# A change to a kernel

A Trainium2 kernel in Tile. Each change is traced through the code before it is run; then its result is given, and at the end why.

## The inputs

From the reference program:

~~~python
D_MODEL = 1024
BATCH = 1
SEQ = 2048
DEPTH = 1
D_MIX = D_MODEL
GLA_WIDTH = D_MIX // 2
GLA_HEADS = 4
GLA_DK = GLA_WIDTH // 2 // GLA_HEADS
GLA_DV = GLA_WIDTH // GLA_HEADS
GLA_RANK = 16
GLA_TAU = 16.0
GLA_CHUNK = 64
DSA_WIDTH = D_MIX - GLA_WIDTH
DSA_HEADS = 8
DSA_DH = DSA_WIDTH // DSA_HEADS
DSA_PATTERN = ((128, 1), (512, 4), (2048, 16))
DSA_BLOCK = 128
REL_BUCKETS = 32
REL_MAX_DIST = 2048
D_FF = 4 * D_MODEL
EPS = 1e-6
NEG = -1e30
IN_SPLITS = (
    GLA_HEADS * GLA_DK,
    GLA_HEADS * GLA_DK,
    GLA_WIDTH,
    GLA_WIDTH,
    GLA_RANK,
    DSA_WIDTH,
    DSA_WIDTH,
    DSA_WIDTH,
)
D_IN = sum(IN_SPLITS)
kernel_name = "hymba_gla_dilated_swa_block"
_drawn_inputs = setup_inputs
def setup_inputs(seed: int = 0) -> dict:
    key = jax.random.key(seed)
    ks = jax.random.split(key, 16)
    f32 = jnp.float32
    nrm = lambda k, shape, scale: jax.random.normal(k, shape, f32) * scale
    return {
        "x": jax.random.normal(ks[0], (BATCH, SEQ, D_MODEL), f32),
        "attn_norm_g": 1.0 + nrm(ks[1], (DEPTH, D_MODEL), 0.02),
        "w_in": nrm(ks[2], (DEPTH, D_MODEL, D_IN), D_MODEL ** -0.5),
        "gla_gate_w2": nrm(ks[3], (DEPTH, GLA_RANK, GLA_HEADS * GLA_DK), GLA_RANK ** -0.5),
        "gla_gate_b": nrm(ks[4], (DEPTH, GLA_HEADS * GLA_DK), 0.1),
        "gla_norm_g": 1.0 + nrm(ks[5], (DEPTH, GLA_WIDTH), 0.02),
        "rel_bias": nrm(ks[6], (REL_BUCKETS, DSA_HEADS), 0.1),
        "w_out": nrm(ks[7], (DEPTH, D_MIX, D_MODEL), D_MIX ** -0.5),
        "mlp_norm_g": 1.0 + nrm(ks[8], (DEPTH, D_MODEL), 0.02),
        "w_ff1": nrm(ks[9], (DEPTH, D_MODEL, D_FF), D_MODEL ** -0.5),
        "w_ff2": nrm(ks[10], (DEPTH, D_FF, D_MODEL), D_FF ** -0.5),
        "final_norm_g": 1.0 + nrm(ks[11], (D_MODEL,), 0.02),
    }
def setup_inputs(seed=0):
    import zlib
    import numpy as np
    out = dict(_drawn_inputs(seed))
    spreads = {}
    factors = {'attn_norm_g': 2.97,
     'gla_gate_b': 3.05,
     'gla_norm_g': 6.558,
     'rel_bias': 6.869,
     'mlp_norm_g': 10.689,
     'final_norm_g': 7.989}
    for name, (base, spread) in spreads.items():
        noise = np.random.default_rng([zlib.crc32(name.encode()), seed]).standard_normal(out[name].shape)
        drawn = base * np.exp(spread * noise) if base else spread * noise
        out[name] = __import__('jax').numpy.asarray(drawn.astype(out[name].dtype))
    for name, factor in factors.items():
        out[name] = (out[name] * factor).astype(out[name].dtype)
    return out
~~~

## The kernel

This version passes the check below. Parts that the changes do not touch are left out, as marked.

~~~python
import math
from contextlib import ExitStack
import numpy as np
import concourse.bass as bass
import concourse.tile as tile
from concourse import mybir
from concourse.masks import make_identity
F32 = mybir.dt.float32
FR = mybir.dt.float32r
I32 = mybir.dt.int32
AF = mybir.ActivationFunctionType
OP = mybir.AluOpType
AX = mybir.AxisListType
S = 2048
D = 1024
NT = S // 128
HT = NT // 2
CH = D // 128
FF = 4096
EPS = 1e-6
BIG = 3e38
NEG = 1e30
GQ, GK, GV, GR, DQ, DK, DV = 0, 256, 512, 1024, 1552, 2064, 2576
DIL = (1, 4, 16)
SLOT = 2112
W1AT = 12
AHEAD, LAG = 3, 2
OTHER = [7, 9, 10, 11, 12, 13] + [14 * k + n for k in (1, 2, 3) for n in (0, 6, 10, 11, 12, 13)]
G0, GE = 8, 56
RELOAD = (10, 11, 12)
BANKS = {"a": 2, "c": 3, "d": 2, "o": 1}
def emit(tc, a, stop=99):
    nc = tc.nc
    V, A, G, T, SP = nc.vector, nc.scalar, nc.gpsimd, nc.tensor, nc.sync
    es = ExitStack()
    const = es.enter_context(tc.tile_pool(name="const", bufs=1))
    up = es.enter_context(tc.tile_pool(name="up", bufs=1))
    psum = es.enter_context(tc.tile_pool(name="psum", bufs=1, space=bass.MemoryType.PSUM))
    dram = es.enter_context(tc.tile_pool(name="dram", bufs=1, space=bass.MemoryType.DRAM))
    def ps(tag):
        return psum.tile([128, 512], F32, name="ps_" + tag, tag=tag, bufs=BANKS[tag])
    def slot(name, dt=F32, n=SLOT):
        return up.tile([128, SLOT], dt, name=name, tag="u", bufs=25)[:, :n]
    def view(t, shape):
        n = int(np.prod(shape))
        names = "abcd"[:len(shape)]
        return t[:, :n].rearrange(f"p ({' '.join(names)}) -> p {' '.join(names)}", **dict(zip(names, shape)))
    def bcast_row(ap, n):
        return bass.AP(tensor=ap.tensor, offset=ap.offset, ap=[[0, 128], [1, n]])
    def mm3(out, sh, sl, mh, ml, first, last):
        T.matmul(out, sh, mh, start=first, stop=False)
        T.matmul(out, sl, mh, start=False, stop=False)
        T.matmul(out, sh, ml, start=False, stop=last)
    def token_rows(ap, c, row, width=D):
        return bass.AP(tensor=ap.tensor, offset=ap.offset + c * 128 * row,
                       ap=[[row, 16], [16 * row, 8], [1, width]])
    A.preload_act_table_set("natural_log_exp_and_others")
    ident = const.tile([128, 128], F32, name="ident")
    make_identity(nc, ident)
    perm = const.tile([128, 128], F32, name="perm")
# ... lines 61 to 63 left out
    pair = const.tile([128, 2], F32, name="pair")
# ... lines 65 to 67 left out
    stats = const.tile([128, 48], F32, name="stats")
    stat_at = [0]
    def stat(n=1):
        if stat_at[0] + n > 48:
            stat_at[0] = 0
        s = stats[:, stat_at[0]:stat_at[0] + n]
        stat_at[0] += n
        return s
    def rstd_of(ssq, width, n=1, bias=eps):
        r = stat(n)
        A.activation(r, ssq, AF.Ln, bias=bias, scale=1.0 / width)
        A.activation(r, r, AF.Exp, scale=-0.5)
        return r
    def normed(src, dst, g):
        ss = stat()
        A.activation(dst, src, AF.Square, accum_out=ss)
        r = rstd_of(ss, D)
        V.scalar_tensor_tensor(dst, src, r, g, op0=OP.mult, op1=OP.mult)
    def split_transposed(src, dst, tags="cd"):
        for q in range(2):
            pv = view(ps(tags[q]), (4, 128))
            for k in range(4):
                T.transpose(pv[:, k, :], src[:, (4 * q + k) * 128:(4 * q + k + 1) * 128], ident)
            oh, ol = dst(q)
            A.activation(oh, pv, AF.Copy)
            V.tensor_tensor(ol, pv, oh.bitcast(F32), op=OP.subtract)
    def T_slots(name, n):
        return [[[view(slot(f"{name}{b}{q}{i}", FR), (4, 512)) for i in range(2)] for q in range(2)] for b in range(n)]
    def T_of(m, t):
        return lambda q: [m[t // 4][q][i][:, :, t % 4 * 128:t % 4 * 128 + 128] for i in range(2)]
    def T_at(m, c, b, cols=slice(0, 512)):
        return [m[b][c // 4][i][:, c % 4, cols] for i in range(2)]
    def log_sigmoid(e, p):
        A.activation(e, p, AF.Abs)
        A.activation(e, e, AF.Exp, scale=-1.0)
        A.activation(e, e, AF.Ln, bias=1.0)
        V.scalar_tensor_tensor(e, p, 0.0, e, op0=OP.min, op1=OP.subtract)
    gqD = dram.tile([2, 128, S], F32, name="gqD")
    gkD = dram.tile([2, 128, S], F32, name="gkD")
    gvD = dram.tile([S, 512], F32, name="gvD")
    srD = dram.tile([S, 512], F32, name="srD")
    glD = dram.tile([S, 256], F32, name="glD")
    qD = [dram.tile([128, 2, S], F32, name=f"qD{p}") for p in range(4)]
    kD = [dram.tile([128, 2, S], F32, name=f"kD{p}") for p in range(4)]
    vD = dram.tile([S, 512], F32, name="vD")
    vN = dram.tile([S, 512], F32, name="vN")
    boD = [[dram.tile([S, 132], F32, name=f"boD{p}_{b}") for b in range(2)] for p in range(4)]
    mixD = dram.tile([S, D], F32, name="mixD")
    hD = dram.tile([S, D], F32, name="hD")
    hTD = dram.tile([2, 7, 128, 4, 512], F32, name="hTD")
    actD = dram.tile([7, 2, FF // 256, 128, 512], F32, name="actD")
    tD = dram.tile([2, FF // 256, 128, 512], F32, name="tD")
    rowD = dram.tile([8, 3, 384], F32, name="rowD")
    rbD = [dram.tile([8, 128, 384], F32, name=f"rbD{d}") for d in range(3)]
    x2 = a["x"].rearrange("o s d -> (o s) d")
    misc = slot("misc")
    gB, gnB, w2b = misc[:, :D], misc[:, D:D + 512], misc[:17, D + 512:D + 768]
    gTs = [misc[:17, D + 768 + 128 * i:D + 896 + 128 * i] for i in range(2)]
    GP = 1056
    xp, bp, acc = slot("xp"), slot("bp"), [slot("acc") for _ in range(3)]
    CX, c11, c12, c21, c22, last = [t[:, GP * q:GP * q + GP] for t in acc for q in range(2)]
    stg_ring = view(last, (4, 264))
    stg_at = [0]
    def stage():
        stg_at[0] = (stg_at[0] + 1) % 4
        return stg_ring[:, stg_at[0]]
    groups = [("dv", DV, 256), ("gr", GR, 264), ("dq", DQ, 128), ("dk", DK, 128), ("dq", DQ + 256, 128),
              ("dk", DK + 256, 128), ("gq", GQ, 128), ("gk", GK, 128), ("gv", GV, 256)]
    NG = len(groups)
    scales = {"dq": -0.125, "gq": 0.125}
    order = (1, 2, 5, 6, 3, 4, 7)
    jobs = [(g, j) for g in range(2 * NG) for j in order]
    w_in = a["w_in"].rearrange("o (c p) n -> p (o c) n", p=128)
    raws = [view(slot("wraw"), (2, 4, 264)) for _ in range(2)]
    combs = [slot("wcomb", FR) for _ in range(3)]
    TF = {j: [slot(f"tb{j}", FR) for _ in range(2 if j < 7 else 1)] for j in order}
    xt = slot("xt")
    TB = {j: [view(t, (4, 512)) for t in TF[j]] for j in order}
    xs = [t[:, D * q:D * q + D] for t in (xp, bp) for q in range(2)] + [c21[:, :D], last[:, :D]]
    xs += [xt[:, D * q:D * q + D] for q in range(2)]
    nTD = dram.tile([7, 128, 4, 512], F32, name="nTD")
    def load_w(g, n, k):
        if g < 2 * NG:
            _, c0, w = groups[g % NG]
            SP.dma_start(raws[n][:, k, :, :w], w_in[:, 4 * k:4 * k + 4, c0 + n * w:c0 + n * w + w])
    def comb(at, w):
        t = view(combs[at % 3], (2, 4, max(w, 256)))
        return [t[:, q, :, :w] for q in range(2)]
    def prep(at):
        if at >= len(jobs):
            return
        g, j = jobs[at]
        kind, _, w = groups[g % NG]
        (a11, a12), (a21, a22) = [[raws[n][:, k, :, :w] for k in range(2)] for n in range(2)]
        hi, lo = comb(at, w)
        src = {1: a11, 2: a12, 5: a21, 6: a21, 3: a12, 4: a22, 7: a21}[j]
        sc = scales.get(kind, 1.0)
        A.activation(hi, src, AF.Copy, scale=sc)
        if sc == 1.0:
            V.tensor_tensor(lo, src, hi.bitcast(F32), op=OP.subtract)
        else:
            V.scalar_tensor_tensor(lo, src, sc, hi.bitcast(F32), op0=OP.mult, op1=OP.subtract)
        if j == 2 and g:
            V.tensor_tensor(a21, a21, a22, op=OP.add)
        if j == 5:
            V.tensor_tensor(a21, a21, a11, op=OP.subtract)
            load_w(g + 1, 0, 0)
            V.tensor_tensor(a12, a12, a21, op=OP.subtract)
        if j == 6:
            V.tensor_tensor(a21, a22, a21, op=OP.subtract)
        if j == 3:
            load_w(g + 1, 0, 1)
        if j == 4:
            load_w(g + 1, 1, 1)
        if j == 7:
            load_w(g + 1, 1, 0)
    def gate(glow, t):
        gT = gTs[t % 2]
        V.memset(gT, 1.0)
        pt = ps("d")
        T.transpose(pt[:16, :128], glow, ident)
        V.tensor_copy(gT[:16], pt[:16, :128])
        pg = ps("d")[:, :256]
        T.matmul(pg, gT, w2b, start=True, stop=True)
        e = stage()[:, :256]
        log_sigmoid(e, pg)
        SP.dma_start(glD[t * 128:t * 128 + 128], e)
    def outputs(g):
        return (c11, (c12, c22)[g % 2], c21, (c22, c12)[g % 2])
    def finish(g, n, k, i):
        kind, c0, w = groups[g % NG]
        tb = 2 * (g // NG) + k
        c = outputs(g)[2 * n + k]
        if w == 128:
            tk = slice(512 * tb, 512 * tb + 512)
            if kind in ("gq", "gk"):
                SP.dma_start((gqD if kind == "gq" else gkD)[n, :, tk], c[:, :512])
                return
            pr = (c0 - (DQ if kind == "dq" else DK)) // 128 + n
            hi = c[:, 512:1024].bitcast(FR)
            A.activation(hi, c[:, :512], AF.Copy)
            V.tensor_tensor(c[:, :512], c[:, :512], hi.bitcast(F32), op=OP.subtract)
            SP.dma_start((qD if kind == "dq" else kD)[pr][:, :, tk], view(c, (2, 512)))
            return
        t = 4 * tb + i
        tk = slice(t * 128, t * 128 + 128)
        s = c[:, i * w:i * w + w]
        if kind == "gr":
            j = n * w
            m = min(w, 512 - j)
            sg = stage()[:, :m]
            log_sigmoid(sg, s[:, :m])
            A.activation(sg, sg, AF.Exp)
            V.tensor_tensor(s[:, :m], sg, s[:, :m], op=OP.mult)
            G.tensor_tensor(s[:, :m], s[:, :m], gnB[:, j:j + m], op=OP.mult)
            SP.dma_start(srD[tk, j:j + m], s[:, :m])
            if m < w:
                gate(s[:, m:w], t)
            return
        j = n * w
        if kind == "dv":
            SP.dma_start(token_rows(vN[:, j:], t, 512, w), s)
        if i == 3:
            SP.dma_start((vD if kind == "dv" else gvD)[512 * tb:512 * tb + 512, j:j + w].rearrange("(i p) n -> p i n", i=4),
                         c[:, :4 * w].rearrange("p (i n) -> p i n", i=4))
    banks, held = [0], {}
    def product(at, i):
        g, j = jobs[at]
        kind, _, w = groups[g % NG]
        two = w == 256
        e = i % 2 if two else 0
        if e == 0:
            held[j, i] = ps("acao"[banks[0] % 4])
            banks[0] += 1
        p = held[j, i - e]
        B, W = TB[j], comb(at, w)
        n = w
        if w == 128:
            n = 512
            for c in range(4):
                mm3(p, W[0][:, c], W[1][:, c], B[0][:, c], B[1][:, c], c == 0, c == 3)
        else:
            q = p[:, e * w:e * w + w]
            tk = slice(i * 128, i * 128 + 128)
            for c in range(4):
                mm3(q, B[0][:, c, tk], B[1][:, c, tk], W[0][:, c], W[1][:, c], c == 0, c == 3)
        def rest():
            if two and e == 0:
                return
            m = n * (1 + e)
            X, c11, c12, c21, c22 = [v[:, (i - e) * n:(i - e) * n + m] for v in (CX, *outputs(g))]
            q = p[:, :m]
            if kind == "dq":
                q, ix, i11, i12, i21, i22 = [v.rearrange(f"p (c {o}) -> p c r i", c=4, i=8) for v, o in
                                             ((q, "r i"), *((v, "i r") for v in (X, c11, c12, c21, c22)))]
            else:
                ix, i11, i12, i21, i22 = X, c11, c12, c21, c22
            def done(*which):
                for t in range(i - e, i + 1):
                    for n, k in which:
                        finish(g, n, k, t)
            if j == 1:
                A.activation(ix, q, AF.Copy)
            elif j == 2:
                V.tensor_tensor(i11, q, ix, op=OP.add)
                done((0, 0))
            elif j == 5:
                A.activation(i22, q, AF.Copy)
            elif j == 6:
                V.tensor_tensor(ix, q, ix, op=OP.add)
                V.tensor_tensor(c12, X, c22, op=OP.add)
            elif j == 3:
                V.tensor_tensor(i12, q, i12, op=OP.add)
                done((0, 1))
            elif j == 4:
                A.activation(i21, q, AF.Copy)
            else:
                V.tensor_tensor(ix, q, ix, op=OP.add)
                V.tensor_tensor(c21, c21, X, op=OP.add)
                V.tensor_tensor(c22, c22, X, op=OP.add)
                done((1, 1), (1, 0))
        return rest
    def bias_rows():
        rb, oh, rbo = xp[:33, :8], view(xp[:33, 8:], (3, 384)), view(bp[:8], (3, 384))
        SP.dma_start(rb[:32], a["rel_bias"])
        V.memset(rb[32:33], NEG)
        V.tensor_scalar(rb[:32], rb[:32], -1.0, None, op0=OP.mult)
        SP.dma_start(oh, a["c_onehot"])
        for d in range(3):
            p = ps("o")
            T.matmul(p[:8, :384], rb, oh[:, d], start=True, stop=True)
            V.tensor_copy(rbo[:, d], p[:8, :384])
        SP.dma_start(rowD, rbo)
    def spread_bias(d, h):
        row = rowD[h:, d]
        tc.keep_in_program_order(
            SP.dma_start(rbD[d][h:h + 2].rearrange("h p n -> p h n"),
                         bass.AP(tensor=row.tensor, offset=row.offset, ap=[[0, 128], [3 * 384, 2], [1, 384]])))
    def split(hi, lo, src):
        A.activation(hi, src, AF.Copy)
        V.tensor_tensor(lo, src, hi.bitcast(F32), op=OP.subtract)
    def x_load(t, dst):
        SP.dma_start(dst, x2[t * 128:t * 128 + 128])
    X = {}
    def x_stat(t):
        ss = stat()
        A.activation(TF[4][0][:, :D], xs[t], AF.Square, accum_out=ss)
        r, X[t] = stat(), stat()
        V.tensor_scalar(r, ss, 1.0 / D, EPS, op0=OP.mult, op1=OP.add)
        G.tensor_tensor(X[t], r, mhalf, op=OP.pow)
    def x_scale(t):
        for cs in (slice(0, 512), slice(512, D)) if t == 0 else (slice(0, D),):
            V.scalar_tensor_tensor(xs[t][:, cs], xs[t][:, cs], X[t], gB[:, cs], op0=OP.mult, op1=OP.mult)
    def transposed(xt, last=None, pin=False, by=ident):
        out = []
        for q in range(2):
            pv = view(ps("cd"[q]), (4, 128))
            for k in range(4):
                of = xt[:, (4 * q + k) * 128:(4 * q + k + 1) * 128]
                ins = T.transpose(pv[:, k, :], last if last is not None and 4 * q + k == 7 else of, by)
                if pin and q + k == 0:
                    tc.keep_in_program_order(ins)
            out.append(pv)
        return out
    def parts(j, i):
        return [v[:, :, i * 128:i * 128 + 128] for v in TB[j]]
    def kept(t, pv):
        for q in range(2):
            A.activation(view(xs[t][:, 512 * q:], (4, 128)), pv[q], AF.Copy)
    def first_half(t, pv):
        i = t % 4
        b11, b21 = [view(xs[i][:, 512 * q:], (4, 128)) for q in range(2)]
        if t < 4:
            split(*parts(1, i), pv[0])
            split(*parts(2, i), pv[1])
            return
        t1, t2 = [view(xs[t][:, 512 * q:], (4, 128)) for q in range(2)]
        V.tensor_tensor(t1, pv[0], b11, op=OP.subtract)
        V.tensor_tensor(t2, pv[1], t1, op=OP.subtract)
        split(*parts(5, i), t1)
        split(*parts(6, i), t2)
        split(*parts(3, i), pv[1])
    def sixth_sum(i):
        b21, t2 = [view(xs[k][:, 512:], (4, 128)) for k in (i, i + 4)]
        V.tensor_tensor(b21, b21, t2, op=OP.subtract)
        split(*parts(4, i), b21)
    def last_sums(i):
        b11, t2 = view(xs[i], (4, 128)), view(xs[i + 4][:, 512:], (4, 128))
        V.tensor_tensor(b11, t2, b11, op=OP.subtract)
        if i == 3:
            TF[7].append(left[0])
            TB[7].append(view(TF[7][1], (4, 512)))
    def second_half():
        b = [view(bp[:, 512 * q:], (4, 128)) for q in range(4)]
        for i in range(4):
            for k in range(2):
                x_load(8 + 4 * k + i, xp[:, D * k:D * k + D])
            yield
            for k in range(2):
                xt = xp[:, D * k:D * k + D]
                ss = stat()
                tc.keep_in_program_order(A.activation(bp[:, :D], xt, AF.Square, accum_out=ss))
                r = rstd_of(ss, D)
                V.scalar_tensor_tensor(xt, xt, r, gB, op0=OP.mult, op1=OP.mult)
            yield
            for k in range(2):
                for q, pv in enumerate(transposed(xp[:, D * k:], pin=True, by=perm)):
                    A.activation(b[2 * k + q], pv, AF.Copy)
                yield
            (b11, b21, b12, b22), (t2, t4, t3) = b, [view(xp[:, 512 * q:], (4, 128)) for q in range(3)]
            V.tensor_tensor(b12, b12, b11, op=OP.subtract)
            V.tensor_tensor(t2, b22, b12, op=OP.subtract)
            for j, v in ((2, b21), (1, b11), (5, b12), (6, t2), (3, b22), (4, t4), (7, t3)):
                if j == 5:
                    yield
                    V.tensor_tensor(t4, b21, t2, op=OP.subtract)
                    V.tensor_tensor(t3, t2, b11, op=OP.subtract)
                SP.dma_start(nTD[j - 1][:, :, i * 128:i * 128 + 128], v)
            yield
    pairs, outs = {}, {}
    def pin(ins, h):
        if h == 0:
            tc.keep_in_program_order(ins)
    def load_head(h):
        pr, hh = divmod(h, 2)
        t = pairs[h] = [slot("qs", FR, S)]
        pin(SP.dma_start(t[0].bitcast(F32), qD[pr][64 * hh:64 * hh + 64].rearrange("r d s -> (r d) s")), h)
        yield
        for part in range(2):
            t.append(slot(f"k{part + 1}", FR, S))
            rows = kD[pr][64 * hh:64 * hh + 64, part]
            pin(SP.dma_start(t[-1].bitcast(F32), bass.AP(tensor=rows.tensor, offset=rows.offset,
                                                         ap=[[2 * S, 64], [0, 2], [1, S]])), h)
            yield
    def reload(n):
        j, cs = order[n // 2], slice(1024 * (n % 2), 1024 * (n % 2) + 1024)
        t = (xp, bp)[n // 2 % 2][:, cs]
        SP.dma_start(t, nTD[j - 1].rearrange("p c s -> p (c s)")[:, cs])
        def rest():
            hi, lo = [v[:, cs] for v in TF[j]]
            tc.keep_in_program_order(A.activation(hi, t, AF.Copy))
            V.tensor_tensor(lo, t, hi.bitcast(F32), op=OP.subtract)
            if n + 4 < 14:
                back.append(reload(n + 4))
        return rest
    with tc.manual_schedule(engines={nc.tensor.engine, nc.vector.engine, nc.scalar.engine, nc.gpsimd.engine}):
        x_load(0, xs[0])
        g1, one = c11[:1, :D], CX[:1, :128]
        A.dma_start(g1, a["attn_norm_g"])
        V.memset(one, 1.0)
        load_w(0, 0, 0)
        x_load(1, xs[1])
        load_w(0, 0, 1)
        x_load(2, xs[2])
        x_load(3, xs[3])
        load_w(0, 1, 0)
        load_w(0, 1, 1)
        for t in range(4, 8):
            x_load(t, xs[t])
        SP.dma_start(gnB, bcast_row(a["gla_norm_g"], 512))
        SP.dma_start(w2b[:16], a["gla_gate_w2"].rearrange("o r k -> (o r) k"))
        SP.dma_start(w2b[16:17], a["gla_gate_b"])
        x_stat(0)
        for q in range(2):
            p = ps("a")
            T.matmul(p, one, g1[:, 512 * q:512 * q + 512], start=True, stop=True)
            V.tensor_copy(gB[:, 512 * q:512 * q + 512], p)
        x_scale(0)
        prep(0)
        def turned(t):
            return transposed(xs[t], by=perm)
        x_stat(1)
        pv0 = turned(0)
        split(*parts(1, 0), pv0[0])
        x_scale(1)
        split(*parts(2, 0), pv0[1])
        rest = product(0, 0)
        prep(1)
        x_stat(2)
        rest()
        pv1 = turned(1)
        kept(0, pv0)
        x_scale(2)
        first_half(1, pv1)
        rest = product(1, 0)
        x_stat(3)
        pv2 = turned(2)
        rest()
        kept(1, pv1)
        a21, a22 = [raws[1][:, k, :, :256] for k in range(2)]
        V.tensor_tensor(a21, a21, a22, op=OP.add)
        x_scale(3)
        x_stat(4)
        first_half(2, pv2)
        rests = [product(at, 1) for at in (0, 1)]
        pv3 = turned(3)
        for rest in rests:
            rest()
        kept(2, pv2)
        x_scale(4)
        x_stat(5)
        first_half(3, pv3)
        rests = [product(at, 2) for at in (0, 1)]
        pv4 = turned(4)
        for rest in rests:
            rest()
        kept(3, pv3)
        x_scale(5)
        prep(2)
        x_stat(6)
        first_half(4, pv4)
        for at in (0, 1):
            product(at, 3)()
        pv = turned(5)
        prep(3)
        prep(4)
        x_stat(7)
        x_scale(6)
        product(2, 0)()
        product(3, 0)()
        first_half(5, pv)
        pv = turned(6)
        product(4, 0)()
        x_scale(7)
        product(2, 1)()
        first_half(6, pv)
        product(3, 1)()
        pv = turned(7)
        product(4, 1)()
        first_half(7, pv)
        for at in (2, 3, 4):
            product(at, 2)()
        left = combs[2:]
        rest = product(2, 3)
        combs[2] = slot("wcomb", FR)
        prep(5)
        sixth_sum(0)
        rest()
        sixth_sum(1)
        rests = [product(at, 3) for at in (3, 4)]
        prep(6)
        for rest in rests:
            rest()
        sixth_sum(2)
        sixth_sum(3)
        for i in range(4):
            last_sums(i)
        for i in range(4):
            split(*parts(7, i), view(xs[i], (4, 128)))
    other, back = second_half(), []
    for at in range(5, len(jobs)):
        g = jobs[at][0]
        if at + 2 > 6:
            prep(at + 2)
        if at in (7 * NG - 7, 7 * NG - 6):
            back.extend(reload(2 * (at - 7 * NG + 7) + k) for k in range(2))
        for i in range(4 if groups[g % NG][2] > 128 else 1):
            product(at, i)()
        if back and at >= 7 * NG - 5:
            back.pop(0)()
            back.pop(0)()
        if at in OTHER:
            next(other)
        if at == len(jobs) - 14:
            heads = load_head(0)
        if at in (len(jobs) - 13, len(jobs) - 10, len(jobs) - 9):
            next(heads)
        if at == 7 * NG + 3:
            bias_rows()
        if 7 * NG + 8 <= at < 7 * NG + 44 and at % 3 == 0:
            spread_bias(2 - (at - 7 * NG - 8) // 12, (at - 7 * NG - 8) // 3 % 4 * 2)
    if stop <= 1:
        es.close()
        return
    def load_v(pr, br, later=lambda n, f, *args: f(*args)):
        vt = view(slot("v"), (NT, 130))
        G.memset(vt[:, :, 0:130:129], 1.0)
        v = vt[:, :, 1:129]
        src = vD[:, pr * 128:pr * 128 + 128]
        if br == 0:
            SP.dma_start(v, src.rearrange("(t p) n -> p t n", p=128))
        elif br == 1:
            w = src.rearrange("(b x r i) n -> b x i r n", b=4, r=4, i=8)
            for b in range(4):
                later(b, lambda b: [SP.dma_start(v[:, 4 * b + r], w[b, :, :, r]) for r in range(4)], b)
        else:
            SP.dma_start(v, vN[:, pr * 128:pr * 128 + 128].rearrange("(p r) n -> p r n", r=16))
        return vt
    nb = [None, None, None]
    def load_bias(d):
        n = 256 if d < 2 else 128
        t = slot(f"nb{d}")
        nb[d] = view(t, (8, n))
        if d == 2:
            nb.append(view(t[:, 1024:], (4, 256)))
        for h in range(8):
            base = rbD[d][h]
            dst = nb[2][:, h] if d == 2 else nb[3][:, h % 4]
            SP.dma_start(dst, bass.AP(tensor=base.tensor, offset=base.offset + 127 + (256 - n),
                                      ap=[[383, 128], [1, n]]))
            if d == 0:
                G.tensor_copy(nb[0][:, h].rearrange("p (w r i) -> p w r i", w=2, r=16),
                              dst.rearrange("p (w i r) -> p w r i", w=2, r=16))
            elif d == 1:
                G.tensor_copy(nb[1][:, h].rearrange("p (w j i) -> p w j i", w=8, j=4),
                              dst.rearrange("p (w i j) -> p w j i", w=8, j=4))
    packed = {}
    def pack_q(h, br, part):
        if part == 0:
            packed[h, br] = slot("qp", FR, S)
        src, dst = pairs[h][0], packed[h, br]
        if br == 1:
            dst = dst[:, 512 * part:512 * part + 512].rearrange("e (r i) -> e i r", r=4)
            src = src[:, 512 * part:512 * part + 512].rearrange("e (i r) -> e i r", r=4)
        else:
            dst = dst.rearrange("e (r i) -> e r i", r=16)[:, 4 * part:4 * part + 4]
            src = src.rearrange("e (i r) -> e r i", r=16)[:, 4 * part:4 * part + 4]
        G.tensor_copy(dst, src)
    def windows(br, n):
        step = (1, 4, 1)[br]
        if br == 2:
            return (n, [0]) if n < 15 else (n - 1, [1])
        return (n, [0]) if n < step else (n - step, [0, 1])
    def k_cols(t, br, first):
        if br == 0:
            return t[:, 128 * first:128 * first + 256]
        if br == 1:
            b, r = divmod(first, 4)
            return t.rearrange("p (x r i) -> p r x i", r=4, i=8)[:, r, 16 * b:16 * b + 32, :]
        return t.rearrange("p (x r i) -> p r x i", r=16, i=8)[:, first:first + 2]
    turn = [0]
    ring = {}
    def work(name):
        i = ring.get(name, 0)
        ring[name] = (i + 1) % 4
        return ring[name + "s"][:, i]
    class Unit:
        def __init__(self, b, ns):
            self.b, self.ns = b, ns
            self.blocks = []
        def scores(self):
# ... lines 609 to 611 left out
            O = self.b.O
            pe = work("pe")
            each = 2 if br < 2 else 1
            for at in range(0, len(self.ns), 2):
                sp = ps("c")
                rest = []
                for e, n in enumerate(self.ns[at:at + 2]):
                    first, used = windows(br, n)
                    q, s = qs[:, 128 * n:128 * n + 128], sp[:, 256 * e:256 * e + 256]
                    T.matmul(s, q, k_cols(k1, br, first), start=True, stop=False)
                    yield
                    T.matmul(s, q, k_cols(k2, br, first), start=False, stop=True)
                    w = 128 * len(used)
                    s = s[:, 128 * used[0]:128 * used[0] + w]
                    p = pe[:, 128 * each * (at + e):128 * each * (at + e) + w]
                    rest.append((n, s, p, w, used, first))
                    if e == 0:
                        yield
                for n, s, p, w, used, first in rest:
                    bias = nb[br][:, h, :] if w == 256 or br == 2 else nb[br][:, h, 128:]
                    nm = O[:, n, 130 + h % 2:131 + h % 2]
                    V.tensor_tensor_reduce(p, s, bias, scale=1.0, scalar=BIG, op0=OP.add, op1=OP.min, accum_out=nm)
                    A.activation(p, p, AF.Exp, bias=nm, scale=-1.0)
                    for i, u in enumerate(used):
                        self.blocks.append((p[:, 128 * i:128 * i + 128], n,
                                            first + ((1, 4, 1)[br] if br < 2 else 1) * u, u == used[0], u == used[-1]))
                yield
        def transpose(self):
            pb = ps("d")
            for i, (src, _, _, _, _) in enumerate(self.blocks):
                T.transpose(pb[:, i * 128:i * 128 + 128], src, ident)
                if i < len(self.blocks) - 1:
                    yield
            w = 128 * len(self.blocks)
            self.pt = work("pt")
            turn[0] ^= 1
# ... lines 648 to 652 left out
        def values(self):
            hh = self.b.h % 2
            cols = slice(hh * 65, hh * 65 + 65)
            for i, (_, n, blk, first, last) in enumerate(self.blocks):
                if n % 4 == 0 and first:
                    self.b.opsum = view(ps("a"), (4, 65))
                T.matmul(self.b.opsum[:, n % 4], self.pt[:, i * 128:i * 128 + 128], self.b.v[:, blk, cols],
                         start=first, stop=last)
                if n % 4 == 3 and last:
                    V.tensor_copy(self.b.O[:, n - 3:n + 1, cols], self.b.opsum)
                yield
    class Branch:
        pass
    def store_branch(pr, br, O, half=1):
        dst = boD[pr][br - 1]
        if br == 1:
            bs = slice(2 * half, 2 * half + 2)
            issue_later(2 - half, dst.rearrange("(b p r) n -> p b (r n)", b=4, r=4)[:, bs],
                        O.rearrange("p (b r) n -> p b (r n)", b=4)[:, bs])
        else:
            issue_later(3, dst.rearrange("(p r) n -> p (r n)", r=16), O.rearrange("p r n -> p (r n)"))
    small = const.tile([128, 96], F32, name="small")
    def combine_load(pr, half):
        ts, u = slice(8 * half, 8 * half + 8), slot("cmb")
        R = [view(u[:, 1056 * b:], (8, 132)) for b in range(2)]
        for b in range(2):
            SP.dma_start(R[b], boD[pr][b].rearrange("(t p) n -> p t n", p=128)[:, ts])
        return R
    def combine(pr, t0, n, loaded, X):
        ts = slice(t0, t0 + n)
        R = [outs[pr, 0][:, ts], *[r[:, t0 % 8:t0 % 8 + n] for r in loaded]]
        at = (small if t0 < 8 else gst["small"])[:, t0 // 4 % 2 * 48 if n == 4 else 0:]
        E, Z, M = view(at, (3, n, 2)), view(at[:, 6 * n:], (2, n, 2)), view(at[:, 10 * n:], (n, 2))
        nm = [r[:, :, 130:132] for r in R]
        den = [r[:, :, 0:130:129] for r in R]
        W = X if pr == 3 else G
        tc.keep_in_program_order(V.tensor_tensor(M, nm[0], nm[1], op=OP.min))
        V.tensor_tensor(M, M, nm[2], op=OP.min)
# ... lines 691 to 718 left out
    def issue_later(n, *args):
        due.append((clock[0] + n, args))
    def issue(now):
        clock[0] = now
        for x in [x for x in due if x[0] <= now]:
            due.remove(x)
            SP.dma_start(*x[1])
# ... lines 726 to 753 left out
    def gla_load(t):
        if t < NT:
            tk = slice(t * 128, t * 128 + 128)
            SP.dma_start(gst["g"][t % 2], glD[tk])
            SP.dma_start(gst["gq"][t % 2], gqD.rearrange("j p s -> p j s")[:, :, tk])
            SP.dma_start(gst["gk"][t % 2], gkD.rearrange("j p s -> p j s")[:, :, tk])
    def gla_load_v(t):
        if t < NT:
            tk = slice(t * 128, t * 128 + 128)
            SP.dma_start(gst["gv"][t % 2], gvD[tk])
            SP.dma_start(gst["sr"][t % 2], srD[tk])
    def gla_decay(t):
        g, ep, em = gst["g"][t % 2], gst["ep"][t % 2], gst["em"][t % 2]
        pb = view(ps("o"), (2, 256))
        for j in range(2):
            T.matmul(pb[:, j, :130], g[:, j * 128:j * 128 + 128], gst["rT"], start=True, stop=True)
        A.activation(ep, pb[:, :, :130], AF.Exp)
        A.activation(em, pb[:, :, :128], AF.Exp, scale=-1.0)
# ... lines 772 to 777 left out
    def gla_scores(t):
        em, pa = gst["em"][t % 2], view(ps("o"), (4, 128))
        for j in range(2):
            T.matmul(pa[:, 2 * j:2 * j + 2], em[:, j], gst["eq"][t % 2][:, j], start=True, stop=True)
        V.copy_predicated(gst["AT"], gst["cm"][:, None, :].to_broadcast([128, 4, 128]), pa)
    def gla_steps():
# ... lines 784 to 787 left out
        for t in range(NT):
# ... lines 789 to 795 left out
            for j in range(2):
                for s in range(2):
                    h, oh = 2 * j + s, po[:, j, s * 128:s * 128 + 128]
                    T.matmul(oh, eq[:, j, s], st[:, j], start=True, stop=False)
                    T.matmul(oh, at[:, h], gv[:, h * 128:h * 128 + 128], start=False, stop=True)
            A.activation(o.rearrange("p (j s) e -> p j (s e)", s=2), po, AF.Copy)
            for h in range(4):
# ... lines 803 to 820 left out
            if more:
                pi, w = view(ps("o"), (2, 256)), gst["w"][1 - t % 2]
                for j in range(2):
                    T.matmul(pi[:, j], kn[:, j], gv[:, j * 256:j * 256 + 256], start=True, stop=True)
                for s in range(2):
                    r = slice(64 * s, 64 * s + 64)
# ... lines 827 to 831 left out
    WO = []
    def load_wo(n):
        for c in range(len(WO), len(WO) + n):
            raw = slot("woraw")[:, :D]
            w = view(slot("wo", FR), (2, D))
            SP.dma_start(raw, wo[:, c])
            A.activation(w[:, 0], raw, AF.Copy)
            V.tensor_tensor(w[:, 1], raw, w[:, 0].bitcast(F32), op=OP.subtract)
            WO.append(w)
    list(heads)
    for part in range(4):
# ... lines 843 to 850 left out
    def alternate(*streams):
        streams = list(streams)
        while streams:
            for x in list(streams):
                if next(x, streams) is streams:
                    streams.remove(x)
    def before(b):
        pr, hh = divmod(b.h, 2)
        if (pr, b.br) not in outs:
            outs[pr, b.br] = view(slot(f"O{b.br}"), (NT, 132))
        b.head, b.O = pairs[b.h], outs[pr, b.br]
    def after(b):
        pr, hh = divmod(b.h, 2)
        if hh and b.br:
            store_branch(pr, b.br, b.O)
        if hh and pr < 3:
            vs[pr + 1, b.br] = load_v(pr + 1, b.br, lambda n, *f: at_unit(clock[0] + AHEAD + 1 + 2 * n, *f))
    units = []
    plan = {}
    def at_unit(n, *f):
        plan.setdefault(n, []).append(f)
    got, running = {}, {}
    def combine_at(pr, t0, n, at, steps):
        if at is not None:
            at_unit(at + AHEAD, lambda: got.update({(pr, t0 // 8): combine_load(pr, t0 // 8)}))
        def step():
            if (pr, t0) not in running:
                running[pr, t0] = combine(pr, t0, n, got[pr, t0 // 8], V if pr == 3 and t0 % 8 else G)
            next(running[pr, t0], None)
        for k in steps:
            at_unit(k + AHEAD, step)
    for pr in range(4):
# ... lines 883 to 885 left out
        for hh, br in seq:
            b = Branch()
            b.h, b.br = 2 * pr + hh, br
            m = 4 if br == 2 else 2
            first = len(units)
            if br:
                for part in range(4) if first else ():
                    at_unit(first - 4 + part, pack_q, b.h, br, part)
            if br == 2 and first:
                pieces = load_head(b.h)
                for n in (13, 11, 8):
# ... lines 897 to 900 left out
            if (pr, br) != (3, 0):
                for n in range(0, NT, m):
                    units.append(Unit(b, range(n, n + m)))
            elif hh:
                for n in range(0, NT, 4):
# ... lines 906 to 910 left out
    NU = len(units)
# ... lines 912 to 914 left out
    for k in range(-AHEAD, NU + LAG):
# ... lines 916 to 930 left out
        alternate(pv, sc, tr)
        if k >= G0 and (k - G0) * GE // 100 > (k - G0 - 1) * GE // 100:
            next(gla, None)
        if 0 <= k - LAG:
            u = units[k - LAG]
            if u.ns[-1] == NT - 1:
                after(u.b)
            elif u.ns[-1] == HT - 1 and u.b.h % 2 and u.b.br == 1:
                store_branch(u.b.h // 2, 1, u.b.O, 0)
    for _ in gla:
# ... lines 941 to 950 left out
    bb, tb = slot("bb"), slot("tb")
    rb, TF, TB = [slot("rb")], {}, {}
    def norm_to_T(src, dst, t):
        normed(src, dst, gM)
# ... lines 955 to 959 left out
        if k == 0:
            return
        (b11, b21, b12, b22), (t2, t4, t3) = b, [view(tb[:, 512 * q:], (4, 128)) for q in range(3)]
        V.tensor_tensor(b12, b12, b11, op=OP.subtract)
        V.tensor_tensor(t2, b22, b12, op=OP.subtract)
        V.tensor_tensor(t4, b21, t2, op=OP.subtract)
        V.tensor_tensor(t3, t2, b11, op=OP.subtract)
        for j, v in ((1, b11), (2, b21), (5, b12), (6, t2), (3, b22), (4, t4), (7, t3)):
            SP.dma_start(hTD[half, j - 1][:, :, i * 128:i * 128 + 128], v)
    turns = [0]
    def reload(j, half, t=None):
        if t is None:
            t = rb[turns[0] % len(rb)]
            turns[0] += 1
        SP.dma_start(t[:, :2048], hTD[half, j - 1].rearrange("p c s -> p (c s)"))
        def rest():
            if j not in TF:
                TF[j] = [slot(f"hb{j}", FR) for _ in range(2)]
                TB[j] = [view(v, (4, 512)) for v in TF[j]]
            for cs in (slice(0, 1024), slice(1024, 2048)):
                split(*[v[:, cs] for v in TF[j]], t[:, cs])
                yield
        return rest()
    def mix_T(t):
        u = view(slot("mx"), (2, D))
        to = D - 128 if t < 8 else D
        for cs in (slice(0, 512), slice(512, to)) if t in (0, 4) else (slice(0, to),):
            SP.dma_start(u[:, 0, cs], mixD[t * 128:t * 128 + 128, cs])
        if t not in tiles[:2]:
            SP.dma_start(u[:, 1], x2[t * 128:t * 128 + 128])
        m = view(slot("mT", FR), (2, CH, 128))
        for q, pv in enumerate(transposed(u[:, 0], outs[3, 0][:, t, 1:129] if t < 8 else None)):
            split(*[m[:, i, 4 * q:4 * q + 4] for i in range(2)], pv)
        return u, m
    w1 = a["w_ff1"].rearrange("o (c p) n -> p (o c) n", p=128)
    NP = FF // 256
    jobs1 = [(g, j) for g in range(2 * NP) for j in order]
    raw1, combs1, acc1 = [], [], []
    def load_w1(g):
        if g < 2 * NP:
            if len(raw1) < 2:
                raw1.append(view(slot("w1raw"), (CH, 256)))
            g0 = g % NP * 256
            SP.dma_start(raw1[g % 2], w1[:, :, g0:g0 + 256])
    def prep1(at):
        if at >= len(jobs1):
            return
        g, j = jobs1[at]
# ... lines 1008 to 1010 left out
        r = raw1[g % 2]
        (a11, a12), (a21, a22) = [[r[:, 4 * k:4 * k + 4, n * 128:n * 128 + 128] for k in range(2)] for n in range(2)]
        c = combs1[at % 4]
        split(c[:, 0], c[:, 1], {1: a11, 2: a12, 5: a21, 6: a21, 3: a12, 4: a22, 7: a21}[j])
        if j == 2:
            V.tensor_tensor(a21, a21, a22, op=OP.add)
        if j == 5:
            V.tensor_tensor(a21, a21, a11, op=OP.subtract)
            V.tensor_tensor(a12, a12, a21, op=OP.subtract)
        if j == 6:
            V.tensor_tensor(a21, a22, a21, op=OP.subtract)
        if j == 7:
            load_w1(g + 2)
    tags = list("acdcadco")
    def bank():
        tags.append(tags.pop(0))
        return ps(tags[-1])
    def product1(at):
# ... lines 1029 to 1035 left out
        B, W = TB[j], combs1[at % 4]
        for c in range(4):
            mm3(p, W[:, 0, c], W[:, 1, c], B[0][:, c], B[1][:, c], c == 0, c == 3)
        def square(v):
            A.activation(v, v, AF.Relu)
            A.activation(v, v, AF.Square)
        def store(q, n, v):
            q.dma_start(actD[n - 1, half, gh], v)
# ... lines 1044 to 1069 left out
    tiles = [8 * half + i + 4 * k for half in range(2) for i in range(4) for k in range(2)]
# ... lines 1071 to 1073 left out
    for at, t in enumerate(tiles):
# ... lines 1075 to 1096 left out
        if at in RELOAD:
            back.append(reload(order[at - RELOAD[0]], 0))
        if at == W1AT:
            load_w1(0)
# ... lines 1101 to 1107 left out
    phases = [(j, half) for j in order2 for half in range(2)]
    raw_a, comb_a, raw_b, comb_b, sums = [], [], [], [], {}
    def load_a(n):
        if n < 4 * len(phases):
            j, half = phases[n // 4]
            if len(raw_a) < 2:
                raw_a.append(view(slot("ra"), (4, 512)))
            SP.dma_start(raw_a[n % 2], actD[j - 1, half, 4 * (n % 4):4 * (n % 4) + 4].rearrange("c p s -> p c s"))
    def prep_a(n):
        if n >= 8 * len(phases):
            return
        if len(comb_a) < 3:
            comb_a.append(view(slot("ca", FR), (2, 2, 512)))
        c = comb_a[n % 3]
        split(c[:, 0], c[:, 1], raw_a[n // 2 % 2][:, n % 2 * 2:n % 2 * 2 + 2])
        if n % 2:
            load_a(n // 2 + 2)
    def load_b(n):
        if n >= 56:
            return
        j, c = order2[n // 8], 2 * (n % 8)
        if len(raw_b) < 2:
            raw_b.append(view(slot("rb2"), (2, 2, 512)))
        pairs2 = tD.rearrange("k c p s -> k p c s")
        of = {(k, m): w2[:, 2 * c + k:2 * c + k + 3:2, 512 * m:512 * m + 512] for k in range(2) for m in range(2)}
        kept = [pairs2[k][:, c:c + 2] for k in range(2)]
        for at, v in enumerate({1: [of[0, 0]], 2: [of[1, 0]], 5: [of[0, 1], of[0, 0]], 6: [of[1, 1], kept[0]],
                                3: [of[1, 1]], 4: [of[1, 0], kept[1]], 7: [of[1, 1], of[0, 1]]}[j]):
            SP.dma_start(raw_b[n % 2][:, at], v)
    def prep_b(n):
        if n >= 56:
            return
        j, c = order2[n // 8], 2 * (n % 8)
        if len(comb_b) < 8:
            comb_b.append(view(slot("cb", FR), (2, 2, 512)))
        v, r = comb_b[n % 8], raw_b[n % 2]
        if j in (5, 6, 4, 7):
            V.tensor_tensor(r[:, 0], r[:, 0], r[:, 1], op=OP.subtract)
        if j in (5, 6):
            SP.dma_start(tD.rearrange("k c p s -> k p c s")[j - 5][:, c:c + 2], r[:, 0])
        split(v[:, 0], v[:, 1], r[:, 0])
        load_b(n + 2)
    def load_h(v, half, t, n):
        rows = hD[1024 * half + 512 * t:1024 * half + 512 * t + 512, 512 * n:512 * n + 512]
        SP.dma_start(v, rows.rearrange("(i p) n -> p i n", p=128))
    def output(C, half, t, i, last=False):
        scr = sums["scr"][:, 512 * (i % 4):512 * (i % 4) + 512]
        ss, part = stat(2), stat()
        for n in range(2):
# ... lines 1157 to 1166 left out
    def taken(ph, i, p):
        j, half = phases[ph]
        R = sums.setdefault(half, {})
        if j == 1 and i == 0:
            R["X"] = view(slot("sumX"), (4, 512))
            for name, t, n in (("a", 0, 0), ("b", 0, 1), ("d", 1, 1)):
                R[name] = view(slot("sum" + name), (4, 512))
                load_h(R[name], half, t, n)
        if "scr" not in sums:
            sums["scr"] = slot("scr")
        X, ca, cb, cd = [R[k][:, i] for k in "Xabd"]
        def add(x, y):
            V.tensor_tensor(x, x, y, op=OP.add)
# ... lines 1180 to 1199 left out
        else:
            add(ca, p)
            add(cd, p)
            output([ca, cd], half, 1, i, ph == len(phases) - 1 and i == 3)
    def mm2(p, n, c, i):
        l, r = comb_a[n % 3], comb_b[n % 8]
        tk = slice(i * 128, i * 128 + 128)
        mm3(p, l[:, 0, c, tk], l[:, 1, c, tk], r[:, 0, c], r[:, 1, c], n % 8 == 0 and c == 0, n % 8 == 7 and c == 1)
    tc.keep_in_program_order(SP.dma_start(gF, bcast_row(a["final_norm_g"], D)))
    rb.append(slot("rb"))
    back = [*back, reload(order[3], 0), reload(order[4], 0), reload(order[5], 0, slot("rt"))]
    load_w1(1)
    for at in range(7):
# ... lines 1213 to 1216 left out
        if at == 1:
            back.append(reload(order[6], 0))
        prep1(at + 2)
        product1(at)
    first, parts_at = 7 * (NP - 1), {}
    for n in range(14):
        parts_at.setdefault(first + 1 + n * 4 // 5, []).append(n // 2)
    halves, begun = {}, set()
    for at in range(7, len(jobs1)):
        if at == first - 2:
            halves.update({n: reload(order[n], 1) for n in range(2)})
        prep1(at + 2)
        product1(at)
        for n in parts_at.get(at, ()):
            next(halves[n])
            if n in begun and n + 2 < 7:
                halves[n + 2] = reload(order[n + 2], 1)
            begun.add(n)
        if at == len(jobs1) - 6:
            for n in range(2):
                load_b(n)
                load_a(n)
        if at in (len(jobs1) - 4, len(jobs1) - 2):
            n = (at + 4 - len(jobs1)) // 2
            prep_b(n)
            prep_a(n)
    BAT = {1: 0, 2: 1, 4: 2, 5: 3, 7: 4, 9: 5, 10: 6, 12: 7}
    left = None
    for ph, (j, half) in enumerate(phases):
        P = [bank() for _ in range(4)]
        for k in range(8):
# ... lines 1248 to 1253 left out
            elif at in BAT:
                prep_b(8 * (ph // 2 + half) + BAT[at])
            if left and k < 4:
                taken(ph - 1, k, left[k])
            if ph < len(phases) - 1 or k < 5:
                for c in range(2):
                    for i in range(4):
                        mm2(P[i], n, c, i)
        left = P
    for i in range(4):
        for k in range(5, 8):
            for c in range(2):
                mm2(left[i], 8 * len(phases) - 8 + k, c, i)
        taken(len(phases) - 1, i, left[i])
    es.close()
def _order():
    r, i = np.divmod(np.arange(128), 8)
    return 16 * i + r
def _buckets(dist):
    n = np.maximum(dist, 0)
    large = 16 + (np.log(np.maximum(n, 1) / 16) / math.log(2048 / 16) * 16).astype(np.int32)
    return np.where(n < 16, n, np.minimum(large, 31)).astype(np.int32)
# ... lines 1276 to 1289 left out
_INS = ["x", "attn_norm_g", "w_in", "gla_gate_w2", "gla_gate_b", "gla_norm_g", "rel_bias", "w_out",
        "mlp_norm_g", "w_ff1", "w_ff2", "final_norm_g"]
def build(nc, inputs, stop=99):
    arrays, aps = {}, {}
    for name in _INS:
        arrays[name] = np.ascontiguousarray(inputs[name])
    arrays.update(_constants())
    for name, v in arrays.items():
        aps[name] = nc.dram_tensor(name, v.shape, mybir.dt.from_np(v.dtype), kind="ExternalInput").ap()
    aps["out"] = nc.dram_tensor("out", (1, S, D), F32, kind="ExternalOutput").ap()
    with tile.TileContext(nc, schedule_with_timeline_sim=True) as tc:
        emit(tc, aps, stop)
    return arrays
def kernel(**inputs):
    import concourse.bacc as bacc
    from concourse.bass_utils import run_bass_kernel_spmd
    nc = bacc.Bacc("TRN2", target_bir_lowering=False, num_devices=1)
    arrays = build(nc, inputs)
    r = run_bass_kernel_spmd(nc, [arrays], core_ids=[0])
    return r.results[0]["out"]
~~~

## The check

Each version is built for the chip and then run in the instruction-level simulator with its race detector on. The run must end, and the outputs must be finite and agree with the reference within bounds. A version can fail by a data race, a semaphore race, a deadlock, NaN or inf, wrong values, a read of memory that it has not written, or a refusal by the build. The simulator fills memory that was never written with NaN and refuses most reads of bytes that still belong to an earlier tile. Tile gives a tile its slot at its first write; tiles of one tag take their slots in the order in which the code first writes them, while other ready work may be reordered; a deadlock over slots is found when the kernel is built.

## Change 1, to the kernel above

~~~diff
--- before.py
+++ after.py
@@ -153,7 +153,7 @@
     def comb(at, w):
         t = view(combs[at % 3], (2, 4, max(w, 256)))
         return [t[:, q, :, :w] for q in range(2)]
-    def prep(at):
+    def prep(at, sums=True):
         if at >= len(jobs):
             return
         g, j = jobs[at]
@@ -169,7 +169,7 @@
             V.scalar_tensor_tensor(lo, src, sc, hi.bitcast(F32), op0=OP.mult, op1=OP.subtract)
         if j == 2 and g:
             V.tensor_tensor(a21, a21, a22, op=OP.add)
-        if j == 5:
+        if j == 5 and sums:
             V.tensor_tensor(a21, a21, a11, op=OP.subtract)
             load_w(g + 1, 0, 0)
             V.tensor_tensor(a12, a12, a21, op=OP.subtract)
@@ -350,13 +350,11 @@
     def sixth_sum(i):
         b21, t2 = [view(xs[k][:, 512:], (4, 128)) for k in (i, i + 4)]
         V.tensor_tensor(b21, b21, t2, op=OP.subtract)
-        split(*parts(4, i), b21)
+    def sixth_part(i):
+        split(*parts(4, i), view(xs[i][:, 512:], (4, 128)))
     def last_sums(i):
         b11, t2 = view(xs[i], (4, 128)), view(xs[i + 4][:, 512:], (4, 128))
         V.tensor_tensor(b11, t2, b11, op=OP.subtract)
-        if i == 3:
-            TF[7].append(left[0])
-            TB[7].append(view(TF[7][1], (4, 512)))
     def second_half():
         b = [view(bp[:, 512 * q:], (4, 128)) for q in range(4)]
         for i in range(4):
@@ -473,12 +471,16 @@
             rest()
         kept(3, pv3)
         x_scale(5)
-        prep(2)
+        prep(2, sums=False)
         x_stat(6)
         first_half(4, pv4)
         for at in (0, 1):
             product(at, 3)()
         pv = turned(5)
+        (a11, a12), (a21, a22) = [[raws[n][:, k, :, :256] for k in range(2)] for n in range(2)]
+        V.tensor_tensor(a21, a21, a11, op=OP.subtract)
+        load_w(1, 0, 0)
+        V.tensor_tensor(a12, a12, a21, op=OP.subtract)
         prep(3)
         prep(4)
         x_stat(7)
@@ -497,28 +499,42 @@
         first_half(7, pv)
         for at in (2, 3, 4):
             product(at, 2)()
-        left = combs[2:]
-        rest = product(2, 3)
+        TF[7].append(combs[2])
+        TB[7].append(view(TF[7][1], (4, 512)))
+        rests = [product(2, 3)]
         combs[2] = slot("wcomb", FR)
         prep(5)
         sixth_sum(0)
-        rest()
         sixth_sum(1)
-        rests = [product(at, 3) for at in (3, 4)]
+        sixth_part(0)
+        rests += [product(at, 3) for at in (3, 4)]
+        sixth_part(1)
+        sixth_sum(2)
+        sixth_sum(3)
+        sixth_part(2)
+        rests[0]()
+        sixth_part(3)
+        for rest in rests[1:]:
+            rest()
+        rests = [product(5, i) for i in range(4)]
         prep(6)
+        for i in (2, 3, 0):
+            last_sums(i)
+        for i in range(4):
+            if i == 1:
+                last_sums(1)
+            if i % 2:
+                rests[i]()
+            split(*parts(7, i), view(xs[i], (4, 128)))
+        rests = [product(6, i) for i in range(4)]
+        prep(7)
         for rest in rests:
             rest()
-        sixth_sum(2)
-        sixth_sum(3)
-        for i in range(4):
-            last_sums(i)
-        for i in range(4):
-            split(*parts(7, i), view(xs[i], (4, 128)))
+        prep(8)
     other, back = second_half(), []
-    for at in range(5, len(jobs)):
+    for at in range(7, len(jobs)):
         g = jobs[at][0]
-        if at + 2 > 6:
-            prep(at + 2)
+        prep(at + 2)
         if at in (7 * NG - 7, 7 * NG - 6):
             back.extend(reload(2 * (at - 7 * NG + 7) + k) for k in range(2))
         for i in range(4 if groups[g % NG][2] > 128 else 1):
~~~

### Trace

1. The hunks, in order.
 - `prep(at, sums=True)`: a flag only.
 - `if j == 5 and sums`: skips two VectorE sums and `load_w(g + 1, 0, 0)` on `raws`.
 - `sixth_sum` loses its split, which becomes `sixth_part` (writes `TB[4]`). `last_sums` loses the append to `TF[7]`/`TB[7]`.
 - `prep(2, sums=False)`; the sums and load are placed after `turned(5)`.
 - The tail of the manual block: `TF[7].append(combs[2])`, new order of sums, splits and rests, and products 5 and 6 and `prep(7)`, `prep(8)` moved inside. Touches tag "u", PSUM tags a/c/o, `xs`, `c21`.
 - The loop starts at 7 and always calls `prep(at + 2)`.

2. Job numbering. `order = (1, 2, 5, 6, 3, 4, 7)`, so jobs 0..6 are j = 1, 2, 5, 6, 3, 4, 7 of group 0 ("dv", w = 256). Jobs 7 and 8 are j = 1, 2 of group 1 (w = 264).

3. Does moving the sums change a weight? `prep(2)` reads a21 (already a21 + a22) into `combs[2]`. Then come `x_stat(6)`, `first_half(4)`, products 0 and 1 at i = 3, and `turned(5)`; none names `raws`. Next a21 -= a11, `load_w(1, 0, 0)` overwrites a11, a12 -= a21: the same three in the same order. `prep(3)` (j = 6) reads a21 afterwards, and `prep(4)` (j = 3) reads a12 after that. The new names are bound by `(a11, a12), (a21, a22) = ...` with slices [128, 4, 256], all SBUF fp32 on VectorE. The load is traced after the a11 read, so Tile gives it the wait.

4. Comb buffers, `combs[at % 3]`.
 - `prep(5)` writes a new `combs[2]`. `product(2, 3)` is called before `combs[2] = slot("wcomb", FR)`, so its view is the old tile.
 - `prep(6)` writes `combs[0]`; its last reader `product(3, 3)` is now emitted before it.
 - `prep(7)` writes `combs[1]`, read last by `product(4, 3)`, earlier in the text.
 - `prep(8)` writes the new `combs[2]`, after all four `product(5, i)`.
 - The loop's `prep(9)` writes `combs[0]` after `product(6, 3)`.
 No value is lost.

5. Is the old `combs[2]` safe as `TF[7][1]`? The append precedes the reassignment, so it takes the old tile. Its first new write is the lo part of `split(*parts(7, 0), ...)`, long after `product(2, 3)`, the last reader; Tile tracks that tile, so the write waits on the matmul. `TB[7]` has two views before any `parts(7, i)` and before `product(6, 0)`.

6. Slot count in tag "u", 25 slots. Tiles: misc, xp, bp, acc 3 (6), raws 2 (8), combs 3 (11), TF for j < 7 12 (23), tb7 (24), xt (25), and the new wcomb (26). A slot comes at first write. tb7 is first written in `split(*parts(7, 0), ...)`, so up to there 25 tiles are live, with the new wcomb and `TF[4][1]`. tb7 then needs one release. Candidate: xt, holding xs[6] and xs[7].
 Who reads xt last? `sixth_sum(2)`, `sixth_sum(3)`, `last_sums(2)`, `last_sums(3)`. The new order is `for i in (2, 3, 0)` and only then the split for i = 0. `last_sums(1)`, which comes later, reads xs[5] = `last[:, :D]`, in acc[2], not xt. So when ScalarE reaches the tb7 write, its wait is on VectorE instructions placed earlier, which themselves wait on nothing later. No cycle over slots.

7. `c21` is also xs[4]. `rests[1]` of product 5 (j = 4) does `A.activation(i21, q, AF.Copy)` onto c21[:, 0:512]; `rests[3]` onto c21[:, 512:1024]. The value t2 of tile 4 sits in xs[4][:, 512:]. Its last readers are `sixth_sum(0)` and `last_sums(0)`, both before the loop. Its lower half t1 was last read in `first_half(4)`. Is anything destroyed early? No: both writes follow the last reads, and ordering across VectorE and ScalarE comes from tracking.

8. xs[5] is in `last`, which is also the stage ring. `stage()` is called only for "gr" and the gate, in group 1 at the earliest, from job 8's rest on; `last_sums(1)` is earlier. Rests of jobs 2..4 touch c22, X, c12 only, and c22 ends at column 1056 where `last` begins.

9. Sixth operands. Sequence: sum 0, sum 1, part 0, part 1, sum 2, sum 3, part 2, part 3. Each part follows its own sum; it reads xs[i][:, 512:]. All four parts precede `product(5, i)`. `last_sums` then changes xs[i][:, :512] only, so the part data is not disturbed. Each `split(*parts(7, i), view(xs[i], ...))` follows `last_sums(i)`: for 0, 2, 3 before the loop, for 1 at `if i == 1`.

10. PSUM banks, "acao" counter. Jobs 0/1 take 0:a, 1:c, 2:a, 3:o. Jobs 2,3,4 at i = 0 take 4:a, 5:c, 6:a; at i = 2 take 7:o, 8:a, 9:c. Product 5 takes 10:a and 11:o, product 6 takes 12:a and 13:c.
 - Before product 5, `rests[0]()` reads 7:o and `rests[1:]` read 8:a and 9:c. Number 10 needs 6 released (evacuated by `product(4, 1)()`), 11 needs 7. Both are met.
 - 12:a needs 8, already read. 13:c has three buffers.
 - Job 7 takes 14:a, needing 10, read by `rests[1]` in the split loop.
 TensorE never waits on a rest placed after it. Tiles in use at one time occupy different banks, so the ScalarE reads of 10 run beside writes to 11 without a bank collision, the hazard the Trainium skill's PSUM page describes.

11. Were any rests dropped? With w = 256, `if two and e == 0: return`, so `rests[0]` and `rests[2]` of product 5 do nothing; the odd ones are called. All four of product 6 are called. Order of accumulation: j = 5, 6, 3 at i = 3, as before; j = 7 adds X onto c21 and c22 after j = 4 filled c21.

12. The early weights. `prep(7)` reads group 1's a11, loaded at the moved `load_w(1, 0, 0)`. `prep(8)` reads a12 (`load_w(1, 0, 1)` in `prep(4)`) and sums a21 + a22 (loads in `prep(6)` and `prep(5)`). All are traced first. A 264-wide comb fills 2 x 4 x 264 = 2112 elements, exactly a slot.

13. The loop from 7: `OTHER` begins at 7, and no other condition names 5 or 6. `prep(at + 2)` starts at 9. Each job is prepared once: 0 to 8 inside, the rest here. `left` is no longer read in `last_sums`, and the later `left = None` is independent. The body of `finish` for "dv" is printed and uses no stage.

14. Weighing. No omitted part bears on the change. The riskiest new access is the first write of tb7 with 25 slots full, placed before `last_sums(1)`; `for i in (2, 3, 0)` closes it, because xt's last readers come before. Next is the c21 overwrite of xs[4], closed by `last_sums(0)` standing before the loop. The forecast is a pass.

Verdict before the run: it passes the check (chance of passing: 91 in 100).

### Result

The version passed the check.

## Why change 1 passed

A near version deadlocked:

~~~text
DeadlockException: Deadlock detected!
Tile tb7_136 (needed by I-691, InstActivation from kernel.py::307) is waiting for a slot of tag 'u' of pool 'up' (bufs=25); all of that tag's slots are held by acc_116, acc_117, acc_118, bp_115, misc_113, tb1_124, tb1_125, tb2_126, tb2_127, tb3_132, tb3_133, tb4_134, tb4_135, tb5_128, tb5_129, tb6_130, tb6_131, wcomb_121, wcomb_122, wcomb_123, wcomb_590, wraw_119, wraw_120, xp_114, xt_137.
If the tiles on a line above must be live at the same time, raise bufs= for their tag or give some of them another tag.
  line 1320, in kernel: arrays = build(nc, inputs)
  line 1313, in build: with tile.TileContext(nc, schedule_with_timeline_sim=True) as tc:
~~~

From that version to this one:

~~~diff
--- before.py
+++ after.py
@@ -519,6 +519,9 @@
         rests = [product(5, i) for i in range(4)]
         prep(6)
+        for i in (2, 3, 0):
+            last_sums(i)
         for i in range(4):
-            last_sums(i)
+            if i == 1:
+                last_sums(1)
             if i % 2:
                 rests[i]()
~~~

Rule, from the message and the code: a tile whose tag is full waits at its first write until another tile's last access is done, and an in-order engine must not need that write to reach the access.

`slot("tb7", FR)` is first written by the ScalarE half of `split(*parts(7, 0), ...)`. By then 25 tiles hold tag "u", the fourth wcomb among them. The one whose use is about to end is xt, holding xs[6] and xs[7]; its last readers are `last_sums(2)` and `last_sums(3)`. The line `for i in (2, 3, 0)` puts both ahead of the first split, so VectorE reaches them without needing tb7.

The near version called `last_sums(i)` inside the split loop. After `last_sums(0)`, VectorE's next work was the subtract in `split`, which needs the ScalarE result; that activation waited for xt's slot, and xt's readers stood behind the subtract on VectorE. The message agrees: an InstActivation needs tb7_136, and the 25 holders include xt_137 and wcomb_590. It does not name the waiting VectorE pair; that comes from the code. `last_sums(1)` may stay late because it reads xs[5], in acc. The kernel before the change was safe because all four `last_sums` preceded every split into `parts(7, i)`.

The trace in hindsight. The forecast was right. Step 6 decided it: it counted 26 tiles against 25 slots, named xt as the tile to be released, and placed `last_sums(2)` and `last_sums(3)` before tb7's first write. The holders in the message, recounted, are 25 and match its list with tb7 excluded. The pass settles in the simulator the doubts about c21 over xs[4] (step 7) and the PSUM turns (step 10); the same on a chip is not run. No step rested on left-out lines.

To carry over. When sums and splits are interleaved in a fixed engine order with a tag's slots full, find the new tile's first write and check that every last reader of the tile it replaces comes earlier on its engine than any instruction that depends on that write.
